# A change to a kernel

A Trainium2 kernel in raw Bass. Each change is traced through the code before it is run; then its result is given, and at the end why.

## The inputs

From the reference program:

~~~python
D_MODEL = 1024
BATCH = 1
SEQ = 2048
DEPTH = 1
DEC_BATCH = 1
DEC_SEQ = 32
PAST_LEN = 1024
CHUNK = 64
D_MIX = D_MODEL
ML_HEADS = 4
ML_DIM = 128
ML_WIDTH = ML_HEADS * ML_DIM
SB_HEADS = 8
SB_DIM = 64
SB_WIDTH = SB_HEADS * SB_DIM
Q_BLOCK = 128
D_FF = 2816
CONV_W = 3
EPS = 1e-6
SPLIT_SIZES = (ML_WIDTH, ML_WIDTH, ML_WIDTH, ML_WIDTH, ML_HEADS, ML_HEADS, SB_WIDTH, SB_WIDTH, SB_WIDTH)
D_IN = 4 * ML_WIDTH + 2 * ML_HEADS + 3 * SB_WIDTH
kernel_name = "hymba_mlstm_stickbreaking_convffn_step"
_drawn_inputs = setup_inputs
def setup_inputs(seed: int = 0) -> dict:
    key = jax.random.key(seed)
    ks = jax.random.split(key, 32)
    nrm = lambda k, shape: jax.random.normal(k, shape, jnp.float32)
    return {
        "x_prompt": nrm(ks[0], (BATCH, SEQ, D_MODEL)),
        "x_sample": nrm(ks[1], (DEC_BATCH, DEC_SEQ, D_MODEL)),
        "c_prompt": nrm(ks[2], (BATCH, D_MODEL)),
        "c_sample": nrm(ks[3], (DEC_BATCH, D_MODEL)),
        "state_mlstm_c": 0.1 * nrm(ks[4], (DEPTH, DEC_BATCH, ML_HEADS, ML_DIM, ML_DIM)),
        "state_mlstm_n": 0.5 * nrm(ks[5], (DEPTH, DEC_BATCH, ML_HEADS, ML_DIM)),
        "state_mlstm_m": 0.5 * nrm(ks[6], (DEPTH, DEC_BATCH, ML_HEADS)),
        "cache_sb_k": nrm(ks[7], (DEPTH, DEC_BATCH, PAST_LEN, SB_HEADS, SB_DIM)),
        "cache_sb_v": nrm(ks[8], (DEPTH, DEC_BATCH, PAST_LEN, SB_HEADS, SB_DIM)),
        "state_ffn_conv": nrm(ks[9], (DEPTH, DEC_BATCH, CONV_W - 1, 2 * D_FF)),
        "w_ada": 0.5 * D_MODEL ** -0.5 * nrm(ks[10], (DEPTH, D_MODEL, 6 * D_MODEL)),
        "b_ada": 0.01 * nrm(ks[11], (DEPTH, 6 * D_MODEL)),
        "norm1_w": 1.0 + 0.02 * nrm(ks[12], (DEPTH, D_MODEL)),
        "w_in": D_MODEL ** -0.5 * nrm(ks[13], (DEPTH, D_MODEL, D_IN)),
        "b_ig": 0.1 * nrm(ks[14], (DEPTH, ML_HEADS)),
        "b_fg": 3.0 + 0.5 * nrm(ks[15], (DEPTH, ML_HEADS)),
        "ml_norm_w": 1.0 + 0.02 * nrm(ks[16], (DEPTH, ML_HEADS, ML_DIM)),
        "sb_q_norm_w": 1.0 + 0.02 * nrm(ks[17], (DEPTH, SB_DIM)),
        "sb_k_norm_w": 1.0 + 0.02 * nrm(ks[18], (DEPTH, SB_DIM)),
        "sb_out_norm_w": 1.0 + 0.02 * nrm(ks[19], (DEPTH, SB_WIDTH)),
        "w_out": D_MIX ** -0.5 * nrm(ks[20], (DEPTH, D_MIX, D_MODEL)),
        "norm2_w": 1.0 + 0.02 * nrm(ks[21], (DEPTH, D_MODEL)),
        "w_up": D_MODEL ** -0.5 * nrm(ks[22], (DEPTH, D_MODEL, 2 * D_FF)),
        "w_conv": CONV_W ** -0.5 * nrm(ks[23], (DEPTH, CONV_W, 2 * D_FF)),
        "b_conv": 0.01 * nrm(ks[24], (DEPTH, 2 * D_FF)),
        "w_down": D_FF ** -0.5 * nrm(ks[25], (DEPTH, D_FF, D_MODEL)),
    }
def setup_inputs(seed=0):
    import zlib
    import numpy as np
    out = dict(_drawn_inputs(seed))
    spreads = {}
    factors = {'cache_sb_k': 4.362,
     'b_fg': 2.693,
     'ml_norm_w': 8.0,
     'sb_q_norm_w': 8.0,
     'sb_k_norm_w': 2.823,
     'sb_out_norm_w': 8.0,
     'norm2_w': 2.784,
     'b_conv': 8.0}
    for name, (base, spread) in spreads.items():
        noise = np.random.default_rng([zlib.crc32(name.encode()), seed]).standard_normal(out[name].shape)
        drawn = base * np.exp(spread * noise) if base else spread * noise
        out[name] = __import__('jax').numpy.asarray(drawn.astype(out[name].dtype))
    for name, factor in factors.items():
        out[name] = (out[name] * factor).astype(out[name].dtype)
    return out
~~~

## The kernel

This version passes the check below. Parts that the changes do not touch are left out, as marked.

~~~python
from contextlib import ExitStack
import numpy as np
import concourse.bass as bass
from concourse import mybir
F32 = mybir.dt.float32
F32R = mybir.dt.float32r
ACT = mybir.ActivationFunctionType
ALU = mybir.AluOpType
AX = mybir.AxisListType
P = 128
D = 1024
KD = D // P
SEQ, DEC, PAST = 2048, 32, 1024
NPT = SEQ // P
NT = NPT + 1
TOK = NT * P
MH, MD = 4, 128
SH, SD = 8, 64
W5 = 512
# ... lines 20 to 24 left out
NMOD = 2 * KD
# ... lines 26 to 32 left out
def at_least(eng, sem, value):
    if not (isinstance(value, int) and value <= 0):
        eng.wait_ge(sem, value)
def tok(t):
    return bass.ds(t * P, P)
class Kernel:
    def __init__(self, nc, ctx, dram):
        self.nc, self.ctx, self.d = nc, ctx, dram
        self.nsem, self.own = 0, []
    def sem(self, name):
        self.nsem += 1
        self.own.append(self.nc.alloc_semaphore(f"{name}_{self.nsem}"))
        return self.own[-1]
    def end_phase(self):
        self.nc.clear_and_free_semaphores(self.own)
        self.own = []
        self.nc.all_engine_barrier()
    def sems(self, *names):
        return [self.sem(n) for n in names]
# ... lines 52 to 54 left out
def sbuf(nc, ctx, name, shape, dt=F32):
    return ctx.enter_context(nc.sbuf_tensor(name, shape, dt))
def psum(nc, ctx, name, shape):
    return ctx.enter_context(nc.psum_tensor(name, shape, F32))
def modulation(k, c):
    nc, d = k.nc, k.d
    loaded, bias_in, zero, sig_ready, silu_ready, mod_psum, rows_ready, mod_turned, mod_ready, scale1, lead = k.sems(
        "c_loaded", "bias_loaded", "zeroed", "sigmoid_ready", "silu_ready", "mod_summed", "mod_rows_ready", "mod_turned",
        "mod_ready", "scale_ready", "scale_plus_one")
    NCH = NMOD // 4
# ... lines 65 to 70 left out
        rows = sbuf(nc, s, "mod_rows", [2, NCH, W5])
        bias = sbuf(nc, s, "b_ada_rows", [2, NCH * W5])
# ... lines 73 to 110 left out
            nc.gpsimd.tensor_copy(c["tri_r"][:], c["tri"][:]).then_inc(zero, 1)
            nc.gpsimd.tensor_copy(c["far_r"][:], c["far"][:]).then_inc(zero, 1)
            nc.gpsimd.tensor_copy(c["ident_r"][:], c["ident"][:]).then_inc(zero, 1)
# ... lines 114 to 146 left out
                mm = nc.tensor.transpose(pt[:, j], rows[:, j // 4, j % 4 * P:(j % 4 + 1) * P], c["ident"][0:2, 0:2])
# ... lines 148 to 163 left out
def normalise(k, c, src, scale, shift0, hH, hL, name="a"):
    nc, d = k.nc, k.d
    NX = 4
    x_in = [k.sem(f"x_loaded{n}") for n in range(NX)]
# ... lines 168 to 180 left out
            def load(i):
                at_least(sp, x_turned, i.t - NX + 1)
                sp.dma_start(x[:, i.j], src[tok(i.t), :]).then_inc(x_in[i.j], 16)
# ... lines 184 to 239 left out
            def turn(i):
                pe.wait_ge(x_scaled, i.t + 1)
                at_least(pe, act_part, i.t - 1)
                for kk in range(KD):
                    mm = nc.tensor.transpose(pT[:, i.u, kk * P:(kk + 1) * P], x[:, i.j, kk * P:(kk + 1) * P],
                                             c["ident"][:])
                mm.then_inc(x_turned, 1)
            turns_of_four(pe, turn)
def project(k, c, hH, hL, w_dram, group0, n_groups, out_dram, normed):
    nc, d = k.nc, k.d
    NB, NS, NR, NW = 5 if normed else 6, 4, 4, 11 if normed else 12
    raw_in = [k.sem(f"w_raw_loaded{n}") for n in range(NR)]
    w_high, w_low, w_used, summed, taken = k.sems("w_high", "w_low", "w_used", "projected", "psum_taken")
    stored = [k.sem(f"proj_stored{n}") for n in range(NS)]
    if normed:
        squared, reduced, std_ready, rstd_ready, scaled, weighted, norm_in, q_scaled, turned, turn_taken = k.sems(
            "squared", "reduced", "std_ready", "rstd_ready", "scaled", "weighted", "norm_w_loaded", "q_weight_scaled",
            "qk_turned", "turn_taken")
# ... lines 258 to 260 left out
    with ExitStack() as s:
# ... lines 262 to 280 left out
        def _(sp):
            def load(g, kk, first=False):
                if not (first and kk < NR):
                    sp.wait_ge(w_low, g * KD + kk - NR + 1)
                sp.dma_start(raw[:, kk % NR],
                             w_dram[bass.ds(group0 + g, 1), kk * P:(kk + 1) * P, :].rearrange("o p n -> (o p) n")
                             ).then_inc(raw_in[kk % NR], 16)
            def group(g, last):
                for t in range(NT):
# ... lines 290 to 292 left out
                    dst = out_dram[bass.ds(group0 + g, 1), t * P:(t + 1) * P, :].rearrange("o p n -> (o p) n")
# ... lines 294 to 303 left out
        def _(act):
            def split(g, kk, free=False):
                act.wait_ge(raw_in[kk % NR], 16 * (g * (KD // NR) + kk // NR + 1))
                if not free and kk < AHEAD:
                    act.wait_ge(summed, (g - 1) * NT)
                elif not free:
                    act.wait_ge(w_used, (g - 1) * (KD - AHEAD) + kk - AHEAD + 1)
                nc.scalar.activation(wH[:, slot(act, g, kk), :], raw[:, kk % NR].unsqueeze(1),
                                     ACT.Copy).then_inc(w_high, 1)
# ... lines 313 to 320 left out
            def std(g, t):
                act.wait_ge(reduced, g * NT + t + 1)
                nc.scalar.activation(nst[:, t % 2, 1], nst[:, t % 2, 0], ACT.Sqrt, bias=c["eps"][:],
                                     scale=1.0 / SD).then_inc(std_ready, 1)
# ... lines 325 to 351 left out
        def _(pool):
            if normed:
                pool.dma_start(nw[:], d["sb_norms"]).then_inc(norm_in, 16)
            def store_turned(n):
                g, t = n // NT, n % NT
                pool.wait_ge(turn_taken, n + 1)
                dst = d["qk_T"][g, :, :, t * P:(t + 1) * P].rearrange("(j a) e t -> (a e) j t", a=2)
# ... lines 359 to 384 left out
        if normed:
            @block.vector
            def _(dve):
# ... lines 388 to 390 left out
                with dve.Fori(0, n_groups) as g:
                    for t in range(NT):
# ... lines 393 to 406 left out
                        nc.vector.tensor_tensor(heads, heads, nw[:, bass.ds(g, 1), :].to_broadcast([P, SH, SD]),
                                                ALU.mult).then_inc(weighted, 1)
        @block.tensor
        def _(pe):
# ... lines 411 to 430 left out
            def turn(n):
                pe.wait_ge(weighted, n + 1)
                at_least(pe, turn_taken, n)
                for j in range(4):
                    mm = nc.tensor.transpose(pT[:, j], stage[:, n % NT % NS, j * P:(j + 1) * P], c["ident"][:])
                mm.then_inc(turned, 1)
            group(0, True)
            if normed:
                group(1, False)
                turn(2 * NT - 2)
                turn(2 * NT - 1)
            elif n_groups > 1:
                with pe.Fori(1, n_groups) as g:
                    group(g, False)
def project_gates(k, c, hH, hL):
    nc, d = k.nc, k.d
    raw_in, high, low, summed, taken, stored = k.sems("wg_loaded", "wg_high", "wg_low", "gates_summed", "gates_taken",
                                                      "gates_stored")
    spans = [(n * W5, W5) for n in range(SEQ // W5)] + [(SEQ, P)]
    with ExitStack() as s:
        raw = sbuf(nc, s, "graw", [P, KD, 8])
        wH = sbuf(nc, s, "gwH", [P, KD, 8], F32R)
        wL = sbuf(nc, s, "gwL", [P, KD, 8], F32R)
        out = sbuf(nc, s, "gout", [8, TOK])
        acc = psum(nc, s, "gacc", [8, 5, W5])
        block = s.enter_context(nc.Block())
        @block.sync
        def _(sp):
            sp.dma_start(raw[:], d["w_gate"].rearrange("(k p) n -> p k n", p=P)).then_inc(raw_in, 16)
            sp.wait_ge(taken, len(spans))
            sp.dma_start(d["gates_d"], out[:]).then_inc(stored, 16)
            sp.wait_ge(stored, 16)
        @block.vector
        def _(dve):
            dve.wait_ge(raw_in, 16)
            nc.vector.tensor_copy(wH[:], raw[:]).then_inc(high, 1)
            dve.wait_ge(high, 1)
            nc.vector.tensor_tensor(wL[:], raw[:], wH[:].bitcast(F32), ALU.subtract).then_inc(low, 1)
            for n, (a, w) in enumerate(spans):
                dve.wait_ge(summed, n + 1)
                nc.vector.tensor_copy(out[:, a:a + w], acc[:, n, 0:w]).then_inc(taken, 1)
        @block.tensor
        def _(pe):
            pe.wait_ge(low, 1)
            for n, (a, w) in enumerate(spans):
                for kk in range(KD):
                    for m, (wt, h) in enumerate(((wH, hH), (wH, hL), (wL, hH))):
# ... lines 478 to 748 stand in the diff
    qk_high, qk_low, qk_turned, qk_taken, v_in, v_high, v_low, w_in = k.sems(
        "qk_high", "qk_low", "qk_turned", "qk_taken", "v_loaded", "v_high", "v_low", "w_out_loaded")
    (q_in, k_in, z_ready, z_bound, e_ready, l_ready, sp_raw, sp_ready, high, low, later_ready, z_full, a_ready, ah_ready,
     al_ready, av_done, zeroed, o_taken, folded, fold_taken, stored) = k.sems(
        "q_loaded", "k_loaded", "z_ready", "z_bounded", "exp_ready", "ln_ready", "softplus_raw", "softplus_ready",
        "softplus_high", "softplus_low", "later_sum_ready", "exponent_ready", "a_ready", "a_high", "a_low", "av_done",
        "zeroed", "o_taken", "o_folded", "fold_taken", "o_stored")
    with ExitStack() as s:
        q = sbuf(nc, s, "bq", [P, 2, SH, P], F32R)
        K = sbuf(nc, s, "bK", [P, N, SH, P], F32R)
        V = sbuf(nc, s, "bV", [P, N, SH, 2, SD], F32R)
        xq = sbuf(nc, s, "bxq", [P, SH, SD])
        xk = sbuf(nc, s, "bxk", [P, N, W5])
        xv = sbuf(nc, s, "bxv", [P, N, W5])
        parts = sbuf(nc, s, "bparts", [P, 2, SH, 3, SD], F32R)
        ring = {n: sbuf(nc, s, f"b{n}", [P, 2, W], dt) for n, dt in (
            ("E", F32), ("L", F32), ("SP", F32), ("SH", F32R), ("SL", F32R), ("A", F32), ("AH", F32R), ("AL", F32R),
            ("CA", F32))}
        Osb = sbuf(nc, s, "bO", [P, W])
        out = sbuf(nc, s, "bout", [P, W5])
        Z = psum(nc, s, "b_z", [P, NZ, W5])
        O = psum(nc, s, "b_out", [P, W5])
        F = psum(nc, s, "b_fold", [DEC, W5])
        pT = psum(nc, s, "b_turn", [P, 2, 4, P])
        block = s.enter_context(nc.Block())
        heads = lambda ap: ap.rearrange("p (h t) -> p h t", t=DEC)
        over_heads = lambda ap: ap[:, 0:DEC].unsqueeze(1).to_broadcast([P, SH, DEC])
        col = lambda h: slice(h * DEC, (h + 1) * DEC)
        @block.sync
        def _(sp):
            own = tok(NPT)
            sp.dma_start(xq[:].rearrange("p h e -> p (h e)"), d["proj_out"][5, own, :]).then_inc(q_in, 16)
            for x, g, cache, sem in ((xk, 6, "past_k", k_in), (xv, 3, "past_v", v_in)):
                sp.dma_start(x[:, 0], d["proj_out"][g, own, :]).then_inc(sem, 16)
                sp.dma_start(x[:, 1:], d[cache].rearrange("(b p) n -> p b n", p=P)).then_inc(sem, 16)
            sp.dma_start(w_out[:], d["w_out"].rearrange("(k p) n -> p k n", p=P)).then_inc(w_in, 16)
            sp.wait_ge(w_in, 16)
            sp.wait_ge(fold_taken, 1)
            sp.dma_start(d["o_d"][SEQ:, :], out[:]).then_inc(stored, 16)
            sp.wait_ge(stored, 16)
# ... lines 789 to 791 left out
        turns += [(n, half, 0, K[:, n, 4 * half:4 * half + 4]) for n in range(N) for half in range(2)]
        turns_of = lambda i: range(0, 4) if i == 0 else range(2 * i + 2, 2 * i + 4)
        @block.scalar
        def _(act):
            def parts_high(i):
# ... lines 797 to 802 left out
                src = xq[:] if i == 0 else xk[:, i - 1].rearrange("p (h e) -> p h e", e=SD)
# ... lines 804 to 807 left out
            for i in range(N + 1):
                if i < N:
                    parts_high(i + 1)
                for n in turns_of(i):
                    act.wait_ge(qk_turned, n + 1)
                    nc.scalar.activation(turns[n][3], pT[:, n % 2], ACT.Copy).then_inc(qk_taken, 1)
            act.preload_act_table_set("natural_log_exp_and_others")
            for m in range(N + 1):
                if m < N:
                    act.wait_ge(z_bound, m + 1)
                    at = ring["E"][:, m % 2]
                    nc.scalar.activation(at, at, ACT.Exp).then_inc(e_ready, 1)
                    act.wait_ge(e_ready, m + 1)
# ... lines 821 to 832 left out
        def _(dve):
            v = nc.vector
            def bound(m):
                dve.wait_ge(z_ready, m + 1)
                if m >= 2:
                    dve.wait_ge(l_ready, m - 1)
                v.tensor_scalar(ring["E"][:, m % 2], Z[:, m % NZ, 0:W], 41.0, None, ALU.min).then_inc(z_bound, 1)
            for i in range(N + 1):
                src = xq[:] if i == 0 else xk[:, i - 1].rearrange("p (h e) -> p h e", e=SD)
# ... lines 842 to 857 left out
                v.tensor_tensor(at, ring["L"][:, m % 2], Z[:, m % NZ, 0:W], ALU.max).then_inc(sp_raw, 1)
                if m == 0:
                    dve.wait_ge(sp_raw, 1)
                    v.tensor_tensor(heads(at), heads(at), over_heads(c["keep"]), ALU.mult).then_inc(sp_ready, 1)
# ... lines 862 to 864 left out
                v.tensor_tensor(ring["SL"][:, m % 2], at, ring["SH"][:, m % 2].bitcast(F32), ALU.subtract).then_inc(low, 1)
# ... lines 866 to 869 left out
                v.tensor_tensor(ring["AL"][:, m % 2], ring["A"][:, m % 2], ring["AH"][:, m % 2].bitcast(F32),
                                ALU.subtract).then_inc(al_ready, 1)
# ... lines 872 to 889 left out
                g.tensor_copy(ring["SH"][:, m % 2], ring["SP"][:, m % 2]).then_inc(high, 1)
# ... lines 891 to 893 left out
                g.tensor_tensor(ring["CA"][:, (m + 1) % 2], ring["CA"][:, m % 2], ring["SP"][:, m % 2],
                                ALU.add).then_inc(later_ready, 1)
        @block.tensor
        def _(pe):
            mm = nc.tensor.matmul
            go = dict(start=False, stop=True, skip_group_check=True)
            def z(m):
                if m >= NZ:
                    pe.wait_ge(ah_ready, m - NZ + 1)
                for h in range(SH):
                    for part in range(2):
                        op = mm(Z[:, m % NZ, col(h)], K[:, blk(m), h], q[:, part, h, 0:DEC],
                                start=(h == 0 and part == 0), stop=(part == 1), skip_group_check=True)
                op.then_inc(z_ready, 1)
            def av(m):
                for n, (src, sem) in enumerate((("AH", ah_ready), ("AL", al_ready))):
                    pe.wait_ge(sem, m + 1)
                    for h in range(SH):
                        op = mm(O[:, col(h)], V[:, blk(m), h].rearrange("p n e -> p (n e)"), ring[src][:, m % 2, col(h)],
                                start=(m == 0 and n == 0 and h == 0), stop=(m == N - 1 and n == 1),
                                skip_group_check=True)
                op.then_inc(av_done, 1)
# ... lines 916 to 946 left out
            for h in range(SH):
                op = mm(F[:, h * SD:(h + 1) * SD], Osb[:, col(h)], c["fold"][:], start=(h == 0), stop=True,
                        skip_group_check=True)
            op.then_inc(folded, 1)
def gate_rows(k, c, gc, dec):
    nc, d = k.nc, k.d
    (loaded, mask_ready, biased, abs_ready, e_ready, l_ready, lf_ready, padded, b_ready, m_ready, mp_ready, u_ready, args_ready,
     w_ready, stored, zeroed, turned, taken, dec_args, dec_sum) = k.sems(
# ... lines 955 to 957 left out
    with ExitStack() as s:
        def row(name):
            return sbuf(nc, s, name, [MH, NT, P])
        IG, FG, AB, LF, B, M, U, G, cm = map(row, ("rIG", "rFG", "rAB", "rLF", "rB", "rM", "rU", "rG", "rcm"))
# ... lines 962 to 965 left out
        W = sbuf(nc, s, "rW", [96, NT, P])
# ... lines 967 to 1053 left out
                mm = nc.tensor.transpose(pw[:, n // 5, (n % 5) * 96:(n % 5 + 1) * 96], W[:, n], c["ident"][0:96, 0:96])
            mm.then_inc(turned, 1)
            pe.wait_ge(dec_args, 1)
            nc.tensor.matmul(pd[:, 0:NT * MH], c["nones"][0:MH, :], dd[:].rearrange("h n g -> h (n g)"),
                             start=True, stop=True).then_inc(dec_sum, 1)
def mlstm(k, c, gc, dec):
    nc, d = k.nc, k.d
    MA = MD + 1
    qkv_in = [k.sem("qkv_loaded0"), k.sem("qkv_loaded1")]
    ug_in = [k.sem("ug_loaded0"), k.sem("ug_loaded1")]
    stored = [k.sem("h_stored0"), k.sem("h_stored1")]
# ... lines 1065 to 1074 left out
    NM = 6 * KD - NMOD
# ... lines 1076 to 1078 left out
        bias = sbuf(nc, s, "mbias", [2, NM * P])
# ... lines 1080 to 1087 left out
        T = sbuf(nc, s, "mT", [P, 2, 3, MH, P])
# ... lines 1089 to 1091 left out
        C = [sbuf(nc, s, "mC0", [P, MH, MA]), sbuf(nc, s, "mC1", [P, MH, MA])]
# ... lines 1093 to 1148 left out
            def body(t, u, r, first):
                pool.wait_ge(h_ready, t + 1)
                pool.dma_start(d["h_d"][tok(t), :], H[:, u].rearrange("p h e -> p (h e)")).then_inc(stored[u], 16)
# ... lines 1152 to 1322 left out
    x_in = [k.sem(f"tile_loaded{n}") for n in range(4)]
    res_in = [k.sem("residual_loaded0"), k.sem("residual_loaded1")]
    stored = [k.sem("x1_stored0"), k.sem("x1_stored1")]
# ... lines 1326 to 1357 left out
            def load(i):
                at_least(sp, turned, i.t - 3)
                sp.dma_start(y[:, i.j, 0:W5], d["h_d"][tok(i.t), :]).then_inc(x_in[i.j], 16)
                sp.dma_start(y[:, i.j, W5:], d["o_d"][tok(i.t), :]).then_inc(x_in[i.j], 16)
                sp.dma_start(o[:, i.j], d["proj_out"][4, tok(i.t), :]).then_inc(x_in[i.j], 16)
# ... lines 1363 to 1376 left out
            def store(i):
                pool.wait_ge(x1_ready, i.t + 1)
                pool.dma_start(d["x1_d"][tok(i.t), :], mix[:, i.u]).then_inc(stored[i.u], 16)
# ... lines 1380 to 1455 left out
            def turn(i):
                pe.wait_ge(y_ready, 2 * i.t + 2)
                at_least(pe, y_low, i.t - 1)
                for kk in range(KD):
                    mm = nc.tensor.transpose(pT[:, i.u, kk * P:(kk + 1) * P], y[:, i.j, kk * P:(kk + 1) * P],
                                             c["ident"][:])
                mm.then_inc(turned, 1)
# ... lines 1463 to 1479 left out
def ffn_up(k, c, hH, hL):
    nc, d = k.nc, k.d
    NV = 5
    WT = (SEQ + DEC) // NV
# ... lines 1484 to 1488 left out
     turned, ends_taken, ends_stored, history_set, stored) = k.sems(
# ... lines 1490 to 1497 left out
        V = sbuf(nc, s, "fV", [P, 2, SEQ + DEC])
# ... lines 1499 to 1513 left out
            def load(i, first):
                for j in range(2):
                    if not first:
                        sp.wait_ge(w_low, 2 * i + j - 1)
                    sp.dma_start(raw[:, j], d["w_up"].rearrange("(q p) n -> p q n", p=P)
                                 [:, :, bass.ds(j * FF + i * P, P)]).then_inc(raw_in[j], 16)
            def store(i):
                sp.wait_ge(act_ready, i + 1)
                sp.dma_start(d["act_d"][0:NPT, :, bass.ds(i, 1), :].rearrange("t p o e -> p t (o e)"),
                             V[:, 0, 0:SEQ].rearrange("p (t e) -> p t e", e=P)).then_inc(stored, 16)
                sp.dma_start(d["act_d"][NPT, :, bass.ds(i, 1), 0:DEC].rearrange("p o e -> p (o e)"),
                             V[:, 0, SEQ:]).then_inc(stored, 16)
# ... lines 1526 to 1537 left out
            def split(i, j, free=False):
                act.wait_ge(raw_in[j], 16 * i + 16)
                if not free:
                    act.wait_ge(up_done, NV * (2 * i + j - 1))
                nc.scalar.activation(wH[:, j], raw[:, j], ACT.Copy).then_inc(w_high, 1)
# ... lines 1543 to 1575 left out
            def body(i, first):
                for j in range(2):
                    pool.wait_ge(w_high, 2 * i + j + 1)
                    if not first:
                        pool.wait_ge(up_done, NV * (2 * i + j - 1))
                    nc.gpsimd.tensor_tensor(wL[:, j], raw[:, j], wH[:, j].bitcast(F32), ALU.subtract).then_inc(w_low, 1)
# ... lines 1582 to 1615 left out
            def body(i, first):
                if first:
                    dve.wait_ge(zeroed, 1)
                conv(i, 0, first)
                conv(i, 1, first)
                dve.wait_ge(silu_ready, i + 1)
                dve.wait_ge(conv_done, 2 * i + 2)
                v.tensor_tensor(V[:, 0], V[:, 0], V[:, 1], ALU.mult).then_inc(act_ready, 1)
# ... lines 1624 to 1653 left out
    x_in = [k.sem("x1_loaded0"), k.sem("x1_loaded1")]
    stored = [k.sem("y_stored0"), k.sem("y_stored1")]
    w_low = [k.sem("w_low_even"), k.sem("w_low_odd")]
    gate_in, w_high, w_used, a_high, a_low, down_done, gated, y_ready = k.sems(
        "gate_loaded", "w_high", "w_used", "act_high", "act_low", "down_done", "gated", "y_ready")
# ... lines 1659 to 1678 left out
        def half_tiles(eng, half, body, start=0):
# ... lines 1680 to 1693 left out
            def weights(half, kk):
                q = half * NF + kk
                if q >= NR:
                    sp.wait_ge(w_low[kk % 2], (q - NR) // 2 + 1)
                sp.dma_start(raw[:, q % NR], d["w_down"][kk * P:(kk + 1) * P, half * W5:(half + 1) * W5])\
                    .then_inc(raw_in[q % NR], 16)
# ... lines 1700 to 1725 left out
            def store(i):
                pool.wait_ge(y_ready, i.n + 1)
                pool.dma_start(d["y_out"][tok(i.t), i.cols], y[:, i.b]).then_inc(stored[i.b], 16)
# ... lines 1729 to 1885 left out
    cols = lambda a, n: f(np.asarray(a).reshape(n, P).T)
# ... lines 1887 to 1921 left out
    for n, rows in enumerate((slice(0, SEQ), slice(SEQ, SEQ + DEC))):
# ... lines 1923 to 1938 left out
~~~

## The check

Each version is built for the chip and then run in the instruction-level simulator with its race detector on. The run must end, and the outputs must be finite and agree with the reference within bounds. A version can fail by a data race, a semaphore race, a deadlock, NaN or inf, wrong values, a read of memory that it has not written, or a refusal by the build. The simulator fills memory that was never written with NaN and refuses most reads of bytes that still belong to an earlier tile.

## Change 1, to the kernel above

~~~diff
--- before.py
+++ after.py
@@ -478,271 +478,215 @@
                         mm = nc.tensor.matmul(acc[:, n, 0:w], wt[:, kk], h[:, kk, a:a + w],
                                               start=(kk == 0 and m == 0), stop=(kk == KD - 1 and m == 2))
                 mm.then_inc(summed, 1)
-LEADS = dict(A=-1, E=2, L=2, LO=0, SP=1, B=3, AL=-2, z=4, av=-3)
 def attention(k, c):
     nc, d = k.nc, k.d
-    NG = SEQ // W5
-    steps = [(T, b) for T in reversed(range(NG)) for b in reversed(range(4 * T + 4))]
-    N = len(steps)
-    NZ, R = 5, 4
-    x_in = [k.sem("qkv_loaded0"), k.sem("qkv_loaded1")]
-    (z_ready, e_ready, l_ready, sp_ready, high, low, later_ready, z_full, a_ready, ah_ready, al_ready, av_done,
-     o_taken, folded, fold_taken, raw_sp, z_bound, ops_high, ops_ready) = k.sems(
-        "z_ready", "exp_ready", "ln_ready", "softplus_ready", "softplus_high", "softplus_low", "later_sum_ready",
-        "exponent_ready", "a_ready", "a_high", "a_low", "av_done", "o_taken", "o_folded", "fold_taken", "softplus_raw",
-        "z_bounded", "operands_high", "operands_ready")
-    stored = [k.sem("o_stored0"), k.sem("o_stored1")]
+    NG, W4 = SEQ // W5, 4
+    chunks = [(h, i, g) for h in range(SH) for i in range(NPT) for g in reversed(range(i // W4 + 1))]
+    N, PER = len(chunks), len(chunks) // SH
+    NZ, NX, RS, RA, RO = 4, 2, 6, 3, 4
+    BIG = 1e18
+    x_in = [k.sem("qk_loaded0"), k.sem("qk_loaded1")]
+    v_in = [k.sem("v_loaded0"), k.sem("v_loaded1")]
+    (ops_high, ops_ready, zero_set, z_ready, e_ready, bounded, l_ready, n_ready, c_ready, x_ready, turned, a_ready,
+     av_done, o_taken, low) = k.sems(
+        "operands_high", "operands_ready", "zero_set", "z_ready", "exp_ready", "exp_bounded", "ln_ready",
+        "softplus_ready", "later_sum_ready", "exponent_ready", "exponent_turned", "a_ready", "av_done", "o_taken", "operand_low")
+    stored = [k.sem(f"o_stored{n}") for n in range(RO)]
     with ExitStack() as s:
-        Q = sbuf(nc, s, "aq", [P, 2, SEQ], F32R)
-        K = sbuf(nc, s, "ak", [P, SEQ], F32R)
-        V = sbuf(nc, s, "av", [P, NPT, 2, SD], F32R)
+        Q = sbuf(nc, s, "aq", [P, 2, 2, SEQ], F32R)
+        K = sbuf(nc, s, "ak", [P, 2, SEQ], F32R)
+        V = sbuf(nc, s, "av", [P, 2, NPT, SD])
         xq = sbuf(nc, s, "axq", [P, 2, W5])
         xk = sbuf(nc, s, "axk", [P, 2, W5])
-        VF = sbuf(nc, s, "avf", [P, NPT, SD])
-        ring = {n: sbuf(nc, s, f"a{n}", [P, R, W5], dt) for n, dt in (
-            ("E", F32), ("L", F32), ("SP", F32), ("SH", F32R), ("SL", F32R), ("A", F32), ("AH", F32R), ("AL", F32R),
-            ("CA", F32))}
-        Osb = sbuf(nc, s, "aO", [P, 2, W5])
-        of = sbuf(nc, s, "aof", [P, 2, 4, SD])
+        S = sbuf(nc, s, "aS", [P, RS, W5])
+        C = sbuf(nc, s, "aC", [P, 2, SEQ + 1])
+        A = sbuf(nc, s, "aA", [P, RA, W5])
+        of = sbuf(nc, s, "aof", [P, RO, SD])
         Z = psum(nc, s, "a_z", [P, NZ, W5])
-        O = psum(nc, s, "a_out", [P, 2, W5])
-        F = psum(nc, s, "a_fold", [P, 4, SD])
+        X = psum(nc, s, "a_x", [P, NX, W5])
+        O = psum(nc, s, "a_out", [P, 2, SD])
         block = s.enter_context(nc.Block())
-        last = {m: T for m, (T, b) in enumerate(steps) if b == 0}
-        first = {m: T for m, (T, b) in enumerate(steps) if b == 4 * T + 3}
-        def cols(m):
-            T, b = steps[m]
-            return slice(max(0, b - 4 * T) * P, W5)
-        def own(m):
-            T, b = steps[m]
-            return slice((b - 4 * T) * P, (b - 4 * T + 1) * P) if b >= 4 * T else None
-        def at(name, m, span=None):
-            return ring[name][:, m % R, span or cols(m)]
-        def freed(eng, sem, h, m, depth=R):
-            at_least(eng, sem, h * N + m - depth + 1)
-        def splits(m):
-            return own(m) is not None or m % 3 == 0
-        n_splits = [sum(splits(x) for x in range(m + 1)) for m in range(N)]
-        def nth_split(h, m):
-            return h * n_splits[-1] + n_splits[m]
-        def before(h, m, depth):
-            if m >= depth:
-                return h, m - depth
-            return None if isinstance(h, int) and h == 0 else (h - 1, m - depth + N)
-        def wait_exps(eng, h, m):
-            if splits(m):
-                at_least(eng, ah_ready, nth_split(h, m))
-            else:
-                at_least(eng, a_ready, h * N + m + 1)
-        def pipeline(eng, ops):
-            def slots(h, span, back, ahead):
-                for n in span:
-                    for op, lead in ops:
-                        m = n + lead
-                        if 0 <= m < N:
-                            op(h, m)
-                        elif m < 0 and back:
-                            op(h - 1, m + N)
-                        elif m >= N and ahead:
-                            op(h + 1, m - N)
-            most, least = max(0, *(a for _, a in ops)), min(0, *(a for _, a in ops))
-            slots(0, range(-most, N), False, True)
-            with eng.Fori(1, SH - 1) as h:
-                slots(h, range(N), True, True)
-            slots(SH - 1, range(N - least), True, False)
-        def next_group(body):
-            def op(h, m):
-                if m in last and not (isinstance(h, int) and h == SH - 1):
-                    body(h + 1, NG - 1 - last[m], m)
+        def blocks(n):
+            h, i, g = chunks[n]
+            return range(W4 * g, min(W4 * g + W4, i + 1))
+        def width(n):
+            return len(blocks(n)) * P
+        def row(n):
+            h, i, g = chunks[n]
+            return h * NPT + i
+        def top(n):
+            h, i, g = chunks[n]
+            return g == i // W4
+        def last_of(r):
+            h, i = divmod(r, NPT)
+            return h * PER + sum(j // W4 + 1 for j in range(i + 1)) - 1
+        def part(ring, depth, n):
+            return ring[:, n % depth, 0:width(n)]
+        def carry(n):
+            h, i, g = chunks[n]
+            at = SEQ - (i + 1) * P + W4 * g * P
+            return C[:, row(n) % 2], at, at + width(n)
+        SPLITS = {4 + 6 * G: G for G in range(NG)}
+        def pipeline(*ops):
+            for step in range(-max(lead for _, lead in ops), N - min(lead for _, lead in ops)):
+                for op, lead in ops:
+                    if 0 <= step + lead < N:
+                        op(step + lead)
+        def next_head(body):
+            def op(n):
+                h, at = divmod(n, PER)
+                if at in SPLITS and h + 1 < SH:
+                    body(h + 1, SPLITS[at], at)
             return op
         @block.sync
         def _(sp):
-            def load(h, n):
-                G = NG - 1 - n
-                at_least(sp, ops_ready, h * NG + n - 1)
+            def load(h, G):
+                n = h * NG + G
+                at_least(sp, ops_ready, n - 1)
                 for x, which in ((xq, 0), (xk, 1)):
-                    src = d["qk_T"][which, bass.ds(h, 1), :, G * W5:(G + 1) * W5].rearrange("o e t -> (o e) t")
+                    src = d["qk_T"][which, h:h + 1, :, G * W5:(G + 1) * W5].rearrange("o e t -> (o e) t")
                     for half in range(2):
                         sp.dma_start(x[half * SD:(half + 1) * SD, n % 2], src).then_inc(x_in[n % 2], 16)
-                if not isinstance(h, int):
-                    sp.wait_ge(av_done, (h - 1) * N + max(m for m in last if last[m] == G) + 1)
-                sp.dma_start(VF[:, 4 * G:4 * G + 4], d["proj_out"][3, G * W5:(G + 1) * W5, bass.ds(h * SD, SD)]
-                             .rearrange("(b p) e -> p b e", p=P)).then_inc(x_in[n % 2], 16)
-            def store(h, n):
-                G = NG - 1 - n
-                sp.wait_ge(fold_taken, h * NG + n + 1)
-                dst = d["o_d"][bass.ds(G * W5, W5), bass.ds(h * SD, SD)].rearrange("(j p) e -> p j e", p=P)
-                sp.dma_start(dst, of[:, n % 2]).then_inc(stored[n % 2], 16)
-            for n in range(NG):
-                load(0, n)
-            with sp.Fori(0, SH - 1) as h:
-                for n in range(NG):
-                    load(h + 1, n)
-                    store(h, n)
-            for n in range(NG):
-                store(SH - 1, n)
-            for n in range(2):
-                sp.wait_ge(stored[n], 16 * SH * NG // 2)
+            def values(h):
+                at_least(sp, av_done, (h - 1) * PER)
+                sp.dma_start(V[:, h % 2], d["proj_out"][3, 0:SEQ, h * SD:(h + 1) * SD]
+                             .rearrange("(b p) e -> p b e", p=P)).then_inc(v_in[h % 2], 16)
+            def store(r):
+                h, i = divmod(r, NPT)
+                sp.wait_ge(o_taken, r + 1)
+                sp.dma_start(d["o_d"][tok(i), h * SD:(h + 1) * SD], of[:, r % RO]).then_inc(stored[r % RO], 16)
+            load(0, 0)
+            load(0, 1)
+            values(0)
+            load(0, 2)
+            load(0, 3)
+            for h in range(SH):
+                more = h + 1 < SH
+                if more:
+                    load(h + 1, 0)
+                    load(h + 1, 1)
+                    values(h + 1)
+                for i in range(NPT):
+                    store(h * NPT + i)
+                    if more and i in (7, 9):
+                        load(h + 1, 2 if i == 7 else 3)
+            for n in range(RO):
+                sp.wait_ge(stored[n], 16 * SH * NPT // RO)
         @block.scalar
         def _(act):
-            def E(h, m):
-                act.wait_ge(z_bound, h * N + m + 1)
-                nc.scalar.activation(at("E", m), at("E", m), ACT.Exp).then_inc(e_ready, 1)
-            def L(h, m):
-                act.wait_ge(e_ready, h * N + m + 1)
-                freed(act, raw_sp, h, m)
-                nc.scalar.activation(at("L", m), at("E", m), ACT.Ln, bias=1.0).then_inc(l_ready, 1)
-            def A(h, m):
-                act.wait_ge(z_full, h * N + m + 1)
-                old = before(h, m, R)
-                if old and splits(old[1]):
-                    act.wait_ge(al_ready, nth_split(*old))
-                freed(act, av_done, h, m)
-                nc.scalar.activation(at("A", m), Z[:, m % NZ, cols(m)], ACT.Exp).then_inc(a_ready, 1)
-                if splits(m):
-                    nc.scalar.activation(at("AH", m), Z[:, m % NZ, cols(m)], ACT.Exp).then_inc(ah_ready, 1)
-            def split(h, n, m=None):
-                G = NG - 1 - n
-                span = slice(G * W5, (G + 1) * W5)
-                act.wait_ge(x_in[n % 2], 80 * (h * (NG // 2) + n // 2 + 1))
-                if m is not None:
-                    act.wait_ge(av_done, (h - 1) * N + m + 1)
+            def E(n):
+                act.wait_ge(z_ready, n + 1)
+                at_least(act, turned, n - RS + 1)
+                nc.scalar.activation(part(S, RS, n), part(Z, NZ, n), ACT.Exp, scale=-1.0).then_inc(e_ready, 1)
+            def L(n):
+                act.wait_ge(bounded, n + 1)
+                at = part(S, RS, n)
+                nc.scalar.activation(at, at, ACT.Ln, bias=1.0).then_inc(l_ready, 1)
+            def weights(n):
+                act.wait_ge(turned, n + 1)
+                at_least(act, av_done, n - RA + 1)
+                nc.scalar.activation(part(A, RA, n), part(X, NX, n), ACT.Exp, scale=-1.0).then_inc(a_ready, 1)
+            def split(h, G, at=0):
+                n, b, span = h * NG + G, h % 2, slice(G * W5, (G + 1) * W5)
+                act.wait_ge(x_in[n % 2], 64 * (n // 2 + 1))
+                at_least(act, z_ready, (h - 1) * PER)
                 cp = nc.scalar.activation
-                cp(K[:, span], xk[:, n % 2], ACT.Copy)
-                cp(Q[:, 0, span], xq[:, n % 2], ACT.Copy)
-                cp(Q[:, 1, span], xq[:, n % 2], ACT.Copy)
-                cp(V[:, 4 * G:4 * G + 4, 0, :], VF[:, 4 * G:4 * G + 4], ACT.Copy).then_inc(ops_high, 1)
+                cp(K[:, b, span], xk[:, n % 2], ACT.Copy)
+                cp(Q[:, b, 0, span], xq[:, n % 2], ACT.Copy)
+                cp(Q[:, b, 1, span], xq[:, n % 2], ACT.Copy).then_inc(ops_high, 1)
             act.preload_act_table_set("natural_log_exp_and_others")
-            for n in range(NG):
-                split(0, n)
-            pipeline(act, [(A, LEADS["A"]), (E, LEADS["E"]), (L, LEADS["L"]), (next_group(split), -4)])
+            for G in range(NG):
+                split(0, G)
+            pipeline((L, 1), (E, 2), (weights, -1), (next_head(split), 0))
         @block.vector
         def _(dve):
             v = nc.vector
-            def SP(h, m):
-                dve.wait_ge(l_ready, h * N + m + 1)
-                freed(dve, later_ready, h, m)
-                freed(dve, low, h, m)
-                v.tensor_tensor(at("SP", m), at("L", m), Z[:, m % NZ, cols(m)], ALU.max).then_inc(raw_sp, 1)
-                if own(m):
-                    dve.wait_ge(raw_sp, h * N + m + 1)
-                    v.tensor_tensor(at("SP", m, own(m)), at("SP", m, own(m)), c["keep"][:], ALU.mult).then_inc(sp_ready, 1)
-            def BOUND(h, m):
-                dve.wait_ge(z_ready, h * N + m + 1)
-                freed(dve, l_ready, h, m)
-                v.tensor_scalar(at("E", m), Z[:, m % NZ, cols(m)], 41.0, None, ALU.min).then_inc(z_bound, 1)
-            def LO(h, m):
-                dve.wait_ge(high, h * N + m + 1)
-                freed(dve, z_full, h, m)
-                v.tensor_tensor(at("SL", m), at("SP", m), at("SH", m).bitcast(F32), ALU.subtract).then_inc(low, 1)
-            def AL(h, m):
-                if not splits(m):
-                    return
-                dve.wait_ge(a_ready, h * N + m + 1)
-                dve.wait_ge(ah_ready, nth_split(h, m))
-                freed(dve, av_done, h, m)
-                v.tensor_tensor(at("AL", m), at("A", m), at("AH", m).bitcast(F32), ALU.subtract).then_inc(al_ready, 1)
-            def OUT(h, m):
-                if m in last:
-                    n = NG - 1 - last[m]
-                    dve.wait_ge(av_done, h * N + m + 1)
-                    at_least(dve, folded, h * NG + n - 1)
-                    v.tensor_copy(Osb[:, n % 2], O[:, n % 2]).then_inc(o_taken, 1)
-            def FOLDED(h, m):
-                if m in last:
-                    n = NG - 1 - last[m]
-                    dve.wait_ge(folded, h * NG + n + 1)
-                    at_least(dve, stored[n % 2], 16 * (h * (NG // 2) + n // 2))
-                    v.tensor_copy(of[:, n % 2], F[:]).then_inc(fold_taken, 1)
-            def split(h, n, m=None):
-                G = NG - 1 - n
-                span = slice(G * W5, (G + 1) * W5)
-                top, bottom = slice(0, SD), slice(SD, P)
-                dve.wait_ge(ops_high, h * NG + n + 1)
-                for dst, x, rows in ((K[:, span], xk[:, n % 2], bottom), (Q[:, 0, span], xq[:, n % 2], bottom),
-                                     (Q[:, 1, span], xq[:, n % 2], top)):
-                    v.tensor_tensor(dst[rows], x[rows], dst[rows].bitcast(F32), ALU.subtract)
-                blocks = slice(4 * G, 4 * G + 4)
-                v.tensor_tensor(V[:, blocks, 1, :], VF[:, blocks], V[:, blocks, 0, :].bitcast(F32),
-                                ALU.subtract).then_inc(ops_ready, 1)
-            for n in range(NG):
-                split(0, n)
-            pipeline(dve, [(SP, LEADS["SP"]), (LO, LEADS["LO"]), (BOUND, LEADS["B"]), (AL, LEADS["AL"]), (OUT, -4),
-                           (FOLDED, -6), (next_group(split), -5)])
+            def bound(n):
+                dve.wait_ge(e_ready, n + 1)
+                at = part(S, RS, n)
+                v.tensor_scalar(at, at, BIG, None, ALU.min).then_inc(bounded, 1)
+            def softplus(n):
+                dve.wait_ge(l_ready, n + 1)
+                at = part(S, RS, n)
+                v.scalar_tensor_tensor(out=at, in0=part(Z, NZ, n), scalar=-1.0, in1=at, op0=ALU.mult,
+                                       op1=ALU.max).then_inc(n_ready, 1)
+            def later(n):
+                buf, a, b = carry(n)
+                dve.wait_ge(n_ready, n + 1)
+                at_least(dve, c_ready, n)
+                if row(n) >= 2:
+                    dve.wait_ge(x_ready, last_of(row(n) - 2) + 1)
+                v.tensor_tensor_scan(buf[:, a:b][:, ::-1], part(S, RS, n)[:, ::-1], part(Z, NZ, n)[:, ::-1],
+                                     buf[:, b:b + 1], ALU.add, ALU.add).then_inc(c_ready, 1)
+            def out(n):
+                r = row(n)
+                if n == last_of(r):
+                    dve.wait_ge(av_done, n + 1)
+                    at_least(dve, stored[r % RO], 16 * (r // RO))
+                    v.tensor_copy(of[:, r % RO], O[:, r % 2]).then_inc(o_taken, 1)
+            dve.wait_ge(zero_set, 1)
+            pipeline((bound, 1), (softplus, 0), (later, 0), (out, -4))
         @block.gpsimd
         def _(pool):
-            ones = lambda n: c["one"][:].to_broadcast([P, n])
-            masked = [sum(own(x) is not None for x in range(m + 1)) for m in range(N)]
             tt = nc.gpsimd.tensor_tensor
-            def HI(h, m):
-                pool.wait_ge(raw_sp, h * N + m + 1)
-                at_least(pool, sp_ready, h * masked[-1] + masked[m])
-                freed(pool, z_full, h, m)
-                tt(at("SH", m), at("SP", m), ones(W5 - cols(m).start), ALU.mult).then_inc(high, 1)
-            def SUM(h, m):
-                at_least(pool, later_ready, h * N + m)
-                freed(pool, z_full, h, m + 1)
-                rest = slice(cols(m).start + (P if own(m) else 0), W5)
-                if own(m):
-                    op = tt(at("CA", m + 1, own(m)), at("SP", m, own(m)), ones(P), ALU.mult)
-                if rest.start < W5:
-                    op = tt(at("CA", m + 1, rest), at("CA", m, rest), at("SP", m, rest), ALU.add)
-                op.then_inc(later_ready, 1)
-            pipeline(pool, [(HI, 1), (SUM, 1)])
+            def exponent(n):
+                buf, a, b = carry(n)
+                pool.wait_ge(c_ready, n + 1)
+                at = part(S, RS, n)
+                tt(at, at, buf[:, a + 1:b + 1], ALU.add).then_inc(x_ready, 1)
+            def split(h, G, at=0):
+                n, b, span = h * NG + G, h % 2, slice(G * W5, (G + 1) * W5)
+                first, second = slice(0, SD), slice(SD, P)
+                pool.wait_ge(ops_high, n + 1)
+                at_least(pool, x_ready, 0 if h == 0 else (h - 1) * PER + at + 1)
+                for m, (dst, x, rows) in enumerate(((K[:, b, span], xk[:, n % 2], second),
+                                                    (Q[:, b, 0, span], xq[:, n % 2], second),
+                                                    (Q[:, b, 1, span], xq[:, n % 2], first))):
+                    at_least(pool, low, 2 * n + m if m else 0)
+                    tt(dst[rows], x[rows], dst[rows].bitcast(F32), ALU.subtract).then_inc(low if m < 2 else ops_ready, 1)
+                pool.wait_ge(ops_ready, n + 1)
+            nc.gpsimd.memset(C[:, :, SEQ:], 0.0).then_inc(zero_set, 1)
+            pool.wait_ge(zero_set, 1)
+            for G in range(NG):
+                split(0, G)
+            pipeline((exponent, 0), (next_head(split), 0))
         @block.tensor
         def _(pe):
-            go = dict(start=False, stop=True, skip_group_check=True)
-            def z(h, m):
-                T, b = steps[m]
-                if T == NG - 1 and b % 4 == 3:
-                    pe.wait_ge(ops_ready, h * NG + NG - b // 4)
-                old = before(h, m, NZ)
-                if old:
-                    wait_exps(pe, *old)
-                span = slice(4 * T * P + cols(m).start, 4 * T * P + W5)
-                for part in range(2):
-                    mm = nc.tensor.matmul(Z[:, m % NZ, cols(m)], K[:, b * P:(b + 1) * P], Q[:, part, span],
-                                          start=(part == 0), stop=(part == 1))
+            def z(n):
+                h, i, g = chunks[n]
+                b, to = h % 2, part(Z, NZ, n)
+                pe.wait_ge(ops_ready, h * NG + i // W4 + 1)
+                at_least(pe, c_ready, n - NZ + 1)
+                span = slice(g * W5, g * W5 + width(n))
+                for half in range(2):
+                    mm = nc.tensor.matmul(to, Q[:, b, half, i * P:(i + 1) * P], K[:, b, span], start=(half == 0),
+                                          stop=(half == 1), skip_group_check=True)
+                if top(n):
+                    mm = nc.tensor.matmul(to[:, width(n) - P:], c["far_r"][:], c["ident_r"][:], start=False, stop=True,
+                                          skip_group_check=True)
                 mm.then_inc(z_ready, 1)
-            def sub(h, m):
-                to = Z[:, m % NZ]
-                pe.wait_ge(raw_sp, h * N + m + 1)
-                if m not in first:
-                    rest = slice(cols(m).start + (P if own(m) else 0), W5)
-                    pe.wait_ge(later_ready, h * N + m)
-                    nc.tensor.matmul(to[:, rest], c["nones"][:], at("CA", m, rest), **go)
-                if own(m):
-                    nc.tensor.matmul(to[:, own(m)], c["ident_r"][:], c["far_r"][:], **go)
-                pe.wait_ge(high, h * N + m + 1)
-                nc.tensor.matmul(to[:, cols(m)], c["tri_r"][:], at("SH", m), **go)
-                pe.wait_ge(low, h * N + m + 1)
-                nc.tensor.matmul(to[:, cols(m)], c["tri_r"][:], at("SL", m), **go).then_inc(z_full, 1)
-            def av(h, m):
-                T, b = steps[m]
-                n = NG - 1 - T
-                if m in first:
-                    at_least(pe, o_taken, h * NG + n - 1)
-                wait_exps(pe, h, m)
-                if not splits(m):
-                    nc.tensor.matmul(O[0:SD, n % 2, cols(m)], VF[:, b], at("A", m), start=False, stop=(m in last),
-                                     skip_group_check=True).then_inc(av_done, 1)
-                    return
-                vb = V[:, b].rearrange("p n e -> p (n e)")
-                nc.tensor.matmul(O[:, n % 2, cols(m)], vb, at("AH", m), start=(m in first), stop=False,
-                                 skip_group_check=True)
-                pe.wait_ge(al_ready, nth_split(h, m))
-                nc.tensor.matmul(O[:, n % 2, cols(m)], vb, at("AL", m), start=False, stop=(m in last),
-                                 skip_group_check=True).then_inc(av_done, 1)
-            def fold(h, m):
-                if m in last:
-                    n = NG - 1 - last[m]
-                    pe.wait_ge(o_taken, h * NG + n + 1)
-                    at_least(pe, fold_taken, h * NG + n)
-                    for j in range(4):
-                        mm = nc.tensor.matmul(F[:, j, :], Osb[:, n % 2, j * P:(j + 1) * P], c["fold"][:],
-                                              start=(j == 0), stop=True, skip_group_check=True)
-                    mm.then_inc(folded, 1)
-            pipeline(pe, [(sub, 0), (av, LEADS["av"]), (z, LEADS["z"]), (fold, -5)])
+            def turn(n):
+                pe.wait_ge(x_ready, n + 1)
+                at_least(pe, a_ready, n - NX + 1)
+                src, to = part(S, RS, n), part(X, NX, n)
+                for j in range(len(blocks(n))):
+                    mm = nc.tensor.transpose(to[:, j * P:(j + 1) * P], src[:, j * P:(j + 1) * P], c["ident"][:])
+                mm.then_inc(turned, 1)
+            def av(n):
+                h, i, g = chunks[n]
+                r = row(n)
+                pe.wait_ge(a_ready, n + 1)
+                if top(n):
+                    at_least(pe, o_taken, r - 1)
+                    if i == 0:
+                        pe.wait_ge(v_in[h % 2], 16 * (h // 2 + 1))
+                weight = part(A, RA, n)
+                for j, b in enumerate(blocks(n)):
+                    mm = nc.tensor.matmul(O[:, r % 2], weight[:, j * P:(j + 1) * P], V[:, h % 2, b],
+                                          start=(top(n) and j == 0), stop=(g == 0 and j == len(blocks(n)) - 1),
+                                          skip_group_check=True)
+                mm.then_inc(av_done, 1)
+            pipeline((z, 3), (turn, -1), (av, -2))
 def attention_sample(k, c, w_out):
     nc, d = k.nc, k.d
     N, NZ, W = NPB + 1, 3, SH * DEC
~~~

### Trace

1. The diff is one hunk.
   - `LEADS` and the `Fori` pipelines go. Work is unrolled over `chunks` (h, i, g), with queries on partitions.
   - New SBUF: Q, K, V with a head buffer, S ring of 6, C of 2, A of 3, `of` of 4.
   - New PSUM: Z four banks, X two, `O = psum(nc, s, "a_out", [P, 2, SD])`.
   - SP loads, values and stores are re-counted. ACT runs E, L, weights, split. DVE runs bound, softplus, scan, out. Pool runs exponent and split. PE runs z, turn, av.

2. Numbers: rows 0-3 have 1 chunk each, 4-7 have 2, 8-11 have 3, 12-15 have 4, so PER = 40 and N = 320. `last_of(0)` = 0, `last_of(3)` = 3, `last_of(15)` = 39. All agree with the chunk order.

3. Is the mathematics the same? E = exp(-z), N = max(ln(1+E), -z) = softplus(-z). The scan forms (N + state) + z, a running sum of softplus(z). `exponent` adds `buf[:, a+1:b+1]`, the sum over later keys only, and the weight is exp(-(softplus(-z) + later)). That equals the old exp(z - softplus(z) - later). The mask operand order is swapped, `far_r` stationary against `ident_r`, which gives far transposed for the transposed layout. Masked entries come first in the reversed scan, where N = -Z for a large far, so the sum stays exactly 0. The value of far is in left-out lines.

4. Can an infinity hurt? exp(-Z) may overflow on a masked or very negative z. `bound` takes the minimum with 1e18 before Ln and before any transpose, so ln gives 41.4 and the max with -Z restores the tail. The overflow is stored for one step in S only. No arithmetic forms inf minus inf.

5. Carry: for i = 5, g = 1, width is 256, a = 2048 - 768 + 512 = 1792 and b = 2048, the column that `nc.gpsimd.memset(C[:, :, SEQ:], 0.0)` writes, with DVE waiting `zero_set`. For g = 0, a = 1280 and b = 1792, written by the previous scan under `at_least(dve, c_ready, n)`. Reuse of the buffer by row r waits on `x_ready` of row r-2. Pool reads C after `c_ready`. Closed.

6. S and Z slots. E(n) waits `turned` >= n-5, so slot n%6 has been transposed. z(n) waits `c_ready` >= n-3, so the scan of n-4, the last reader of that Z bank, is done; E and softplus precede it through bounded, l_ready and n_ready. X: turn(n) waits `a_ready` >= n-1, so weights(n-2) has read bank n%2. A: weights(n) waits `av_done` >= n-2. These four rings hold.

7. Operand splits. `x_in` gets four DMAs of 16 per load, matching `64 * (n // 2 + 1)`. `load` waits `ops_ready` n-1, so split n-2 has finished. ACT waits `z_ready` (h-1)*40, freeing buffer h%2 from head h-2. Pool's `low` waits of 2n+1 and 2n+2 match two increments per split. V of head h waits for all av of head h-2, and `v_in` is counted per parity. Stores reuse `of` after `16 * (r // RO)`.

8. Deadlock? At DVE step s, bound(s+1) needs z(s+1), PE step s-2, which needs scan s-3, already issued. out(s-4) needs av(s-4) at PE step s-2. Loads G = 2 and 3 follow stores 7 and 9, done at DVE steps 15 and 21, while ACT needs them at its steps 16 and 22. By those steps the latest ACT work that DVE needs is E(16) and E(22), issued at ACT steps 14 and 20. No cycle appears.

9. Operands: the scan and `scalar_tensor_tensor` each take one PSUM tensor and one SBUF tensor, which VectorE may do. Pool touches SBUF only. Fp32 weights times fp32 V was already a matmul form of the old code. SBUF shrinks: about 100 KiB against about 122 KiB.

10. The O bank. `[P, 2, SD]` is 2 x 64 x 4 = 512 bytes per partition, so both buffers sit in one 2 KiB bank. The old `[P, 2, W5]` gave each its own. Accumulation: start on row r+1 clears the bits of the whole bank, but row r has ended on PE by then and only its data are needed, so the sums are safe.

11. May DVE read one half while PE writes the other? DVE: `dve.wait_ge(av_done, n + 1)` then `v.tensor_copy(of[:, r % RO], O[:, r % 2])`. PE, first chunk of a row: `at_least(pe, o_taken, r - 1)`. For row 1 that is o_taken >= 0, no wait; for row 2 it is 1, so row 0 has been copied, but row 1 need not be. The guard is for the same half, two rows back.

12. Does another chain order av(n+1) against out(n)? Take n = 3, row 3, and av(4), row 4. out(3) is at DVE step 7, after later(7), which needs z(7) from PE step 4. av(4) is at PE step 6, after z(9), which needs later(5), not later(7). It also needs a_ready 5, from weights(4), which asks av_done >= 2. Neither chain passes through out(3), and out(3) needs only av(3). The two are unordered. Rows of four chunks widen the window: with row 15 as the writer, av(n+1) to av(n+3) all lie near out(n), PE step n+5 needing later(n+4), which immediately precedes out(n).

13. Does this matter when the bytes differ? The Trainium skill's PSUM page says that a TensorE write and a VectorE access to one bank and quadrant collide even at disjoint columns, that the hardware does not arbitrate, and that the reader can get wrong data. All 128 partitions are used on both sides, so every quadrant is shared. Nothing closes it.

14. Weighing: the rings, counts and mathematics close. The transient overflow is bounded, and far's value is unseen. The open fault is the PSUM bank of `a_out`, read by DVE for row r while PE may write row r+1, for nearly every row of every head. The forecast is a PSUM bank conflict.

Verdict before the run: it fails with a data race (chance of passing: 27 in 100).

### Result

The version produced NaN or inf.

~~~text
NonfiniteError: dt.float32@a_z_set:[[2048, 128], [1, 128]]_acted has 8256 nonfinite elements, 50.390625%
~~~

## Trying a fix

The message names a `[128, 128]` activation on `a_z` with 8256 nonfinite elements, which is 128 * 129 / 2: one diagonal block's masked triangle with its diagonal. PE adds `far_r` through `ident_r`, likely a huge negative number there, and raises `z_ready`; the new `E(n)` then takes Exp of `-Z` straight from PSUM, so those elements become inf. `bound` takes the minimum with `BIG` only after `e_ready`, too late. Step 4 saw the overflow but called it harmless. The argument must be limited before Exp: DVE takes max(Z, -41) into S after `z_ready` and `turned`, then ACT exponentiates S. `softplus` still restores `-Z` by its max. The other Exp, in `weights`, has a nonpositive argument. The bank shared by both halves of `a_out`, found in steps 10 to 13, needs two banks.

~~~diff
--- before.py
+++ after.py
@@ -485,5 +485,5 @@
     N, PER = len(chunks), len(chunks) // SH
     NZ, NX, RS, RA, RO = 4, 2, 6, 3, 4
-    BIG = 1e18
+    LOW = -41.0
     x_in = [k.sem("qk_loaded0"), k.sem("qk_loaded1")]
     v_in = [k.sem("v_loaded0"), k.sem("v_loaded1")]
@@ -505,5 +505,5 @@
         Z = psum(nc, s, "a_z", [P, NZ, W5])
         X = psum(nc, s, "a_x", [P, NX, W5])
-        O = psum(nc, s, "a_out", [P, 2, SD])
+        O = psum(nc, s, "a_out", [P, 2, W5])
         block = s.enter_context(nc.Block())
         def blocks(n):
@@ -576,9 +576,9 @@
         def _(act):
             def E(n):
-                act.wait_ge(z_ready, n + 1)
-                at_least(act, turned, n - RS + 1)
-                nc.scalar.activation(part(S, RS, n), part(Z, NZ, n), ACT.Exp, scale=-1.0).then_inc(e_ready, 1)
+                act.wait_ge(bounded, n + 1)
+                at = part(S, RS, n)
+                nc.scalar.activation(at, at, ACT.Exp, scale=-1.0).then_inc(e_ready, 1)
             def L(n):
-                act.wait_ge(bounded, n + 1)
+                act.wait_ge(e_ready, n + 1)
                 at = part(S, RS, n)
                 nc.scalar.activation(at, at, ACT.Ln, bias=1.0).then_inc(l_ready, 1)
@@ -603,7 +603,7 @@
             v = nc.vector
             def bound(n):
-                dve.wait_ge(e_ready, n + 1)
-                at = part(S, RS, n)
-                v.tensor_scalar(at, at, BIG, None, ALU.min).then_inc(bounded, 1)
+                dve.wait_ge(z_ready, n + 1)
+                at_least(dve, turned, n - RS + 1)
+                v.tensor_scalar(part(S, RS, n), part(Z, NZ, n), LOW, None, ALU.max).then_inc(bounded, 1)
             def softplus(n):
                 dve.wait_ge(l_ready, n + 1)
@@ -624,7 +624,7 @@
                     dve.wait_ge(av_done, n + 1)
                     at_least(dve, stored[r % RO], 16 * (r // RO))
-                    v.tensor_copy(of[:, r % RO], O[:, r % 2]).then_inc(o_taken, 1)
+                    v.tensor_copy(of[:, r % RO], O[:, r % 2, 0:SD]).then_inc(o_taken, 1)
             dve.wait_ge(zero_set, 1)
-            pipeline((bound, 1), (softplus, 0), (later, 0), (out, -4))
+            pipeline((bound, 2), (softplus, 0), (later, 0), (out, -4))
         @block.gpsimd
         def _(pool):
@@ -683,5 +683,5 @@
                 weight = part(A, RA, n)
                 for j, b in enumerate(blocks(n)):
-                    mm = nc.tensor.matmul(O[:, r % 2], weight[:, j * P:(j + 1) * P], V[:, h % 2, b],
+                    mm = nc.tensor.matmul(O[:, r % 2, 0:SD], weight[:, j * P:(j + 1) * P], V[:, h % 2, b],
                                           start=(top(n) and j == 0), stop=(g == 0 and j == len(blocks(n)) - 1),
                                           skip_group_check=True)
~~~

Exp now sees at most 41, so its output stays finite. DVE step s needs z(s+2) from PE step s-1, which needs only the scan of s-2; E finds its input in the same step and L one step earlier, so no cycle appears. S slots stay guarded by `turned`. PSUM becomes 4 + 2 + 2 = 8 banks, exactly full, as before the change. What remains is risk in parts the run never reached: the reversed scan, the Pool splits and the precision of the long sums. Chance of passing: 68 in 100.

The patched version passed the check.

The run confirms the finite Exp, though not on a chip; the `a_out` hunks were not tested alone. The patch puts the limit before the Exp, so `E` now waits for DVE, as in the passing kernel.

Two claims in the forecast fail. "needs only the scan of s-2" omits `ops_ready` and the earlier `turn` and `av` in PE's queue. "parts the run never reached" cannot include every Pool split: chunk 0's `z` waits for the first one's `ops_ready`.

## Why change 1 failed

The check's list names NaN or inf as a failure, and the message shows that it applies to intermediate results too: it names the output of an activation, not an output of the kernel.

In the passing kernel `ALU.min` with 41.0 preceded the first Exp, the mask came later in `sub`, and the second Exp had the sign that underflows to 0.

For this overflow only the checker objects: by the code, min with 1e18, Ln, and the max with -Z give the right finite value. Not run on a chip.

The trace in hindsight. Step 4 went wrong in closing the overflow with "The overflow is stored for one step in S only. No arithmetic forms inf minus inf." It assumed that an inf counts only if it spreads, while the check lists inf as a failure of its own.

The printed code was enough. The old mask had to drive `ACT.Exp` to about 0, so far is very negative, and `scale=-1.0` turns that round. `BIG` placed after the Exp shows that results above 1e18 were expected there. Chunk 0 meets it on every schedule, before any `av`, so step 14, which called the overflow "bounded", should have ranked it above a possible conflict. Step 3 called far's value unseen, yet its sign follows from its use, and so does its rough size: it must outweigh any score. The lines that set `far` are left out, so this is inferred; the count of 8256 in the message agrees with it.

Steps 10 to 13 describe a second fault whose numbers recount correctly: both halves of `a_out` share a bank, and the Trainium skill's PSUM page says that a TensorE write and a VectorE read there at the same time collide. The first run stopped before it could show this. The patched version lacks it: `[P, 2, W5]` gives each half a bank.

To carry over. When a change flips the sign of an exponent or moves a mask ahead of an Exp, evaluate the masked entries at the Exp itself: a clamp after it does not help where the check rejects any inf on the way.
